# A change to a kernel

A Trainium2 kernel in raw Bass. Each change is traced through the code before it is run; then its result is given, and at the end why.

## The inputs

From the reference program:

~~~python
D_MODEL = 1024
BATCH = 1
SEQ = 512
DEPTH = 2
HEAD_DIM = 64
N_HEADS_A = 8
N_HEADS_B = 8
N_KV_HEADS_B = 2
DILATED_BRANCHES = ((128, 1), (512, 4), (2048, 16))
WINDOW_B = 128
REL_BUCKETS = 32
REL_MAX_DIST = 1024
N_REL_HEADS = N_HEADS_A + N_HEADS_B
D_ATTN_IN = (3 * N_HEADS_A + N_HEADS_B + 2 * N_KV_HEADS_B) * HEAD_DIM
D_ATTN_OUT = (N_HEADS_A + N_HEADS_B) * HEAD_DIM
RWKV_HEAD = 64
RWKV_HEADS = D_MODEL // RWKV_HEAD
DECAY_LORA = 64
AAA_LORA = 64
GATE_LORA = 128
D_FF = 4 * D_MODEL
N_ATTN_LAYERS = (DEPTH + 1) // 2
N_RWKV_LAYERS = DEPTH // 2
NORM_EPS = 1e-6
GN_EPS = 64e-5
NEG_INF = -1e30
F32 = jnp.float32
DEPTH_2 = 1
PLE_DIM = 256
S5_WIDTH = 512
S5_GROUP = 16
S5_GROUPS = S5_WIDTH // S5_GROUP
S5_STATE = 64
S5_DT_MIN = 1e-3
S5_DT_MAX = 1e-1
LRU_WIDTH = 1280
LRU_HEADS = 10
LRU_HEAD_DIM = LRU_WIDTH // LRU_HEADS
LRU_C = 8.0
CONV_WIDTH = 4
IN_COLS = 2 * S5_WIDTH + 2 * LRU_WIDTH + 2 * D_MODEL
_drawn_inputs = setup_inputs
def setup_inputs(seed=0):
    out = dict(first_inputs(seed))
    for name, value in second_inputs(seed + 1).items():
        if name != "x":
            out[name + "_2"] = value
    return out
def setup_inputs(seed=0):
    import zlib
    import numpy as np
    out = dict(_drawn_inputs(seed))
    spreads = {}
    factors = {'attn_sink': 8.0,
     'rk_gn_b': 4.613,
     'rk_w1': 5.709,
     'rk_w2': 6.013,
     's5_a_re_2': 64.0,
     's5_a_im_2': 37.576,
     's5_log_dt_2': 45.056,
     's5_b_re_2': 52.864,
     's5_b_im_2': 54.632,
     's5_c_re_2': 52.768,
     's5_c_im_2': 51.952,
     'conv_b_2': 5.697,
     'lru_b_a_2': 44.761,
     'lru_b_x_2': 8.0,
     'g_post_2': 2.849}
    for name, (base, spread) in spreads.items():
        noise = np.random.default_rng([zlib.crc32(name.encode()), seed]).standard_normal(out[name].shape)
        drawn = base * np.exp(spread * noise) if base else spread * noise
        out[name] = __import__('jax').numpy.asarray(drawn.astype(out[name].dtype))
    for name, factor in factors.items():
        out[name] = (out[name] * factor).astype(out[name].dtype)
    return out
~~~

## The kernel

This version passes the check below. Parts that the changes do not touch are left out, as marked.

~~~python
from contextlib import ExitStack
import numpy as np
import concourse.bass as bass
from concourse import mybir
P = 128
SEQ = 512
D = 1024
DT = D // P
FF = 4 * D
FT = FF // P
HEAD = 64
NORM_EPS = 1e-6
# ... lines 13 to 16 left out
RING = 4
AHEAD = 2
BLOCK = UPB * P
CH = 64
NCH = SEQ // CH
LEVELS = 6
S5W, S5G, S5N = 512, 32, 64
ST = S5G * S5N // P
XT = S5W // P
LRUW = 1280
LT = LRUW // P
# ... lines 28 to 66 left out
FIRST_BLOCK, FIRST_TILE, LAST_TILE, SPLIT_COUNT = plan()
SHAPE = {name: (n, k) for name, n, k in DENSE}
NBLOCKS = len(LAST_TILE)
IN_TILES = ([("s5x", x) for x in range(XT)] + [("lrux", x) for x in range(LT)] + [("gs", x) for x in range(DT)]
            + [("gl", x) for x in range(DT)] + [("s5g", x) for x in range(XT)] + [("lrug", x) for x in range(LT)])
# ... lines 72 to 81 stand in the diff
S5_PAIRS = ST // 2
def s5_in_after(p):
# ... lines 84 to 88 left out
for _name, _n in [("norm_g", 8 * DT), ("mu_prev", 6 * DT), ("mu_next", 6 * DT), ("k_k", DT), ("k_a", DT),
                  ("r_k", DT), ("gn_w", DT), ("gn_b", DT), ("w0", 2 * DT), ("a0", 2 * DT), ("g_pre", DT),
                  ("g_post", DT), ("a_re", ST), ("a_im", ST), ("log_dt", ST), ("s5_d", XT),
                  ("conv_w", CONV * LT), ("conv_b", LT), ("b_a", LT), ("b_x", LT), ("lam", LT),
                  ("sink", 16)]:
    COLS[_name] = _at
    _at += _n
# ... lines 96 to 104 stand in the diff
def constants():
    c = np.zeros((P, NCONST), np.float32)
    def put(name, a):
        c[:, CONSTS[name]:CONSTS[name] + a.shape[1]] = a
# ... lines 109 to 118 left out
    def level(rows_first, l):
# ... lines 120 to 130 left out
def bias_constants():
# ... lines 132 to 136 left out
    onehot = np.zeros((32, 2 * SEQ), np.float32)
# ... lines 138 to 144 left out
def program(nc, t, out):
    ctx = ExitStack()
    with ctx:
# ... lines 148 to 150 left out
        def sem(name):
            if name not in sems:
                sems[name] = ctx.enter_context(nc.semaphore(name))
            return sems[name]
# ... lines 155 to 163 left out
        consts = sb("consts", NCONST)
        sq = sb("sq", 2 * SEQ)
        rstd = sb("rstd", SEQ)
        small = sb("small", 64)
# ... lines 168 to 171 left out
        lines_dram = nc.dram_tensor("bias_lines", [16, 2 * SEQ], F32)
# ... lines 173 to 185 left out
        def bank(b, width=SEQ):
            return ps[:, b * SEQ:b * SEQ + width]
        def tile(buf, i):
            return buf[:, bass.ts(i, SEQ)]
# ... lines 190 to 195 left out
        def const(name, i=0, width=P):
            return consts[:, CONSTS[name] + i * width:CONSTS[name] + (i + 1) * width]
# ... lines 198 to 208 left out
        def derived(at, n=1):
            return der[:, at:at + n]
        wbuf = take(DT * SEQ)
# ... lines 212 to 220 left out
        line_sb, line_const = attnT[0:16, 0:2 * SEQ], attnT[0:16, 2 * SEQ:4 * SEQ]
        rel_sb, onehot = attnT[0:32, 4 * SEQ:4 * SEQ + 16], attnT[0:32, 5 * SEQ:7 * SEQ]
        bias0 = stage0 + (DT + 5 + DT) * SEQ + 4 * 640
        attn_u_hi = take_rounded("attn_u_hi", DT * SEQ)
# ... lines 225 to 230 left out
        mid, mid_lo, mid_hi = take_parts("mid", FT // 2 * SEQ)
        mlp_u_hi = take_rounded("mlp_u_hi", DT * SEQ)
        relu = [take(SEQ) for _ in range(2)]
# ... lines 234 to 236 left out
        rT = wbuf
        kk = take(DT * SEQ)
        kTr = take(DT * SEQ)
# ... lines 240 to 252 left out
        R = [{name: spare.pop(0) for name in SCORES} for _ in range(2)]
# ... lines 254 to 264 left out
        def over_pairs(engine, body):
            def fixed(i):
                return lambda per, c=0: i * per + c
# ... lines 268 to 315 left out
        def tmp(n):
            return arena[:, tmp0 + n * ST:tmp0 + (n + 1) * ST]
        y_ready, y_taken = sem("y_ready"), sem("y_taken")
# ... lines 319 to 321 left out
        def _(sp):
            def stream(first, end):
                b = first
                while b < end:
                    step, m = None, 1
                    while b >= RING and b + RING * (m + 1) <= end:
                        now = [LAST_TILE[b + RING * m + j - RING] for j in range(RING)]
                        was = [LAST_TILE[b + RING * (m - 1) + j - RING] for j in range(RING)]
                        gaps = {x - y for x, y in zip(now, was)}
                        if len(gaps) != 1 or step not in (None, min(gaps)):
                            break
                        step, m = min(gaps), m + 1
                    if m >= 2:
                        with sp.Fori(0, m) as i:
                            for j in range(RING):
                                sp.wait_ge(y_ready, i * step + LAST_TILE[b + j - RING])
                                slot = (b + j) % RING
                                sp.dma_start(ring[:, slot * BLOCK:(slot + 1) * BLOCK],
                                             t["wall"][bass.ds(i * RING + b + j, 1)].rearrange("a p n -> (a p) n")
                                             ).then_inc(landed[slot], 16)
                        b += RING * m
                    else:
                        if b >= RING:
                            sp.wait_ge(y_ready, LAST_TILE[b - RING])
                        slot = b % RING
# ... lines 347 to 359 stand in the diff
                    src = bass.AP(lines_dram, head * (2 * SEQ), [[1, P], [1, SINK_W]])
                    sp.dma_start(bias[2 * half + e], src).then_inc(sem(f"bias_landed_{2 * half + e}"), 16)
            sp.wait_ge(sem("lines_stored"), 16)
            sp.wait_ge(sem("s5c_ready"), 1)
            load_bias(0, 0)
            load_bias(0, 1)
            with sp.Fori(1, 4) as i:
                for half in range(2):
                    sp.wait_ge(sem("s_biased"), i * 16 + (8 * half - 8))
# ... lines 369 to 379 left out
            b0, t0 = FIRST_BLOCK["w_in"], FIRST_TILE["w_in"]
            stream(FIRST_BLOCK["o"], b0 + RING)
            sp.wait_ge(y_ready, t0)
            sp.wait_ge(sem("sq_used"), 9 * DT)
            for n in range(2):
                sp.wait_ge(sem(f"table_stored_{n}"), 16 * ST // 2)
            sp.dma_start(s5b[:, :], t["s5_b"]).then_inc(sem("s5b_landed"), 16)
            def load_table(j):
                if j >= 2:
                    sp.wait_ge(sem("s5_part"), 3 * (j - 1))
                sp.dma_start(s5_table[j % 2], tables_dram[j]).then_inc(sem(f"table_landed_{j % 2}"), 16)
            loads = 0
            for n in range(RING, len(IN_TILES)):
# ... lines 393 to 395 left out
                sp.wait_ge(y_ready, LAST_TILE[b0 + n - RING])
                slot = (b0 + n) % RING
                sp.dma_start(ring[:, slot * BLOCK:(slot + 1) * BLOCK], t["wall"][b0 + n]).then_inc(landed[slot], 16)
            assert loads == ST
# ... lines 400 to 406 stand in the diff
                def product(i, j, x):
                    unit = j * k + x
                    b = b0 + unit // UPB
                    if unit % UPB == 0 or x == 0:
                        if name in SPLIT:
                            pe.wait_ge(sem("weights_split"), i * (per * k // UPB) + SPLIT_COUNT[b])
                        else:
                            rounds = per * k // UPB // RING if steps > 1 else 0
                            pe.wait_ge(landed[b % RING], i * (16 * rounds) + 16 * (b // RING + 1))
# ... lines 416 to 422 stand in the diff
                        nc.tensor.matmul(y, w_hi, high, start=x == 0, stop=False)
                        nc.tensor.matmul(y, w_lo, high, start=False, stop=False)
# ... lines 425 to 435 stand in the diff
                        first = LEAD
                        for x in range(k):
                            lead(x)
                            for j in range(LEAD):
                                if x == 0:
                                    bank_free(i, j)
                                mm = product(i, j, x)
                                if x == k - 1:
                                    mm.then_inc(y_ready, 1)
# ... lines 445 to 450 stand in the diff
                            after(j)
                if steps == 1:
# ... lines 453 to 457 left out
            def mean_square(n, x):
                pe.wait_ge(sem("sq_ready"), DT * n + x + 1)
                if x == 0 and n:
                    pe.wait_ge(sem("rms_ready"), n)
                nc.tensor.matmul(bank(7), const("mean"), square_tile(n, x),
                                 start=x == 0, stop=x == DT - 1).then_inc(sem("sq_used"), 1)
            def tile_before(n):
                return lambda j: mean_square(n, j - 1) if j else None
            def split_tile(n, norm=None):
                def ready(x):
                    if norm is not None:
# ... lines 469 to 483 stand in the diff
                    n = 2 * m + e
# ... lines 485 to 501 left out
            def values(m):
# ... lines 503 to 508 left out
                for x in range(first, end):
                    for e in range(2):
                        at = x * 640 + (i * P if half == 0 else 512) + e * HEAD
                        mm = nc.tensor.matmul(bank(6 + half)[e * HEAD:(e + 1) * HEAD, qi * P:(qi + 1) * P],
# ... lines 513 to 518 left out
            t0, b0 = FIRST_TILE["v"], FIRST_BLOCK["qk"]
            for j in range(5):
                pe.wait_ge(y_taken, t0 + j - 1)
# ... lines 522 to 524 left out
                for tok in range(4):
                    for x in range(DT):
# ... lines 527 to 531 left out
                        nc.tensor.matmul(y, high, w_hi, start=x == 0, stop=False)
                        nc.tensor.matmul(y, high, w_lo, start=False, stop=False)
# ... lines 534 to 539 stand in the diff
                    scores(m + 2)
                turn(2 * m)
                turn(2 * m + 1)
                if m >= 1:
                    values(m - 1)
# ... lines 545 to 551 stand in the diff
                    dense(f"up{n}{part}", lambda x: (tile(mlp_u_hi, x), u_lo_tile(x)), **kw)
                def down(half, **kw):
                    dense(f"down{n}{'ab'[half]}", lambda x: (tile(mid_hi, x), tile(mid_lo, x)), rhs_ready=lambda j, x: (
                        pe.wait_ge(sem("mid_split"), FT * n + FT // 2 * half + x + 1) if j == 0 else None), **kw)
# ... lines 556 to 562 stand in the diff
                mean_square(4, x)
            def head_norm(x):
# ... lines 565 to 567 left out
                nc.tensor.matmul(bank(6 + x % 2), const("head_sum"), sq[:, x % 2 * SEQ:(x % 2 + 1) * SEQ],
                                 start=True, stop=True).then_inc(sem("kk_summed"), 1)
# ... lines 570 to 579 left out
            def each(out, a, alone):
                pe.nop(nofuse=True)
                for c in range(NCH):
                    for e in range(2):
                        rows, at = slice(e * HEAD, (e + 1) * HEAD), slice(c * CH, (c + 1) * CH)
                        mm = nc.tensor.matmul(out[rows, at], a[:, at], alone[e][:, at], start=True, stop=True)
                return mm
            def each_turned(out, a):
                for at in range(0, SEQ, P):
                    mm = nc.tensor.transpose(out[:, at:at + P], a[:, at:at + P], const("ident"))
                return mm
            A, B, C, O = [[bank(4 * d + x) for d in range(2)] for x in range(4)]
# ... lines 592 to 603 left out
                    nc.tensor.matmul(O[d], const("head_mean"), F[d]["al"], start=True, stop=True
                                     ).then_inc(sem("mean_ready"), 1)
# ... lines 606 to 609 left out
                    nc.tensor.matmul(O[d], const("head_sum"), F[d]["kd"], start=True, stop=True
                                     ).then_inc(sem("bonus_ready"), 1)
# ... lines 612 to 615 left out
                    nc.tensor.matmul(O[d], const("head_mean"), F[d]["be"], start=True, stop=True
                                     ).then_inc(sem("var_ready"), 1)
            def pair(parity, n, prev, nxt):
                F = feats[parity]
# ... lines 620 to 622 left out
                    each(A[d], F[d]["be"], R[d]["al_alone"]).then_inc(sem("scores_ready"), 1)
# ... lines 624 to 640 left out
                    each(A[d], F[d]["be"], R[d]["ro_alone"]).then_inc(sem("scores_ready"), 1)
# ... lines 642 to 647 left out
                    each_turned(B[d], F[d]["be"]).then_inc(sem("scores_ready"), 1)
# ... lines 649 to 669 left out
                        each(B[d], R[d]["TT"], R[d]["X_alone"]).then_inc(sem("dt_ready"), 1)
# ... lines 671 to 684 left out
                for j in range(NCH):
                    for d in range(2):
# ... lines 687 to 692 left out
                        for e in range(2):
                            rows = slice(e * HEAD, (e + 1) * HEAD)
                            if j == 0:
                                mm = nc.tensor.matmul(A[d][rows, 0:CH], R[d]["Ma"][:, at], v_alone[e][:, at],
                                                      start=True, stop=True)
                            else:
                                mm = nc.tensor.matmul(A[d][rows, 0:CH], F[d]["al"][:, at], s_alone[j % 2][d][e],
# ... lines 700 to 709 left out
                    for d in range(2):
# ... lines 711 to 717 left out
                        for e in range(2):
                            rows = slice(e * HEAD, (e + 1) * HEAD)
                            mm = nc.tensor.matmul(B[d][rows, 0:CH], R[d]["T"][:, at], w_alone[d][e], start=True, stop=True)
# ... lines 721 to 730 left out
                    for d in range(2):
# ... lines 732 to 736 left out
                        if j < NCH - 1:
                            for e in range(2):
                                rows = slice(e * HEAD, (e + 1) * HEAD)
                                mm = nc.tensor.matmul(C[d][rows, 0:CH], F[d]["be"][:, at], u_alone[d][e],
                                                      start=False, stop=True)
                            mm.then_inc(sem("s_ready_rw"), 1)
                        for e in range(2):
                            rows = slice(e * HEAD, (e + 1) * HEAD)
                            mm = nc.tensor.matmul(O[d][rows, at], u_alone[d][e], R[d]["Mb"][:, at],
# ... lines 746 to 758 left out
            over_pairs(pe, pair)
            out_means(last, feats[(DT - 1) % 2])
# ... lines 761 to 767 stand in the diff
                mean_square(8, x)
            def s5_in(p):
# ... lines 770 to 773 left out
                pe.wait_ge(y_taken, FIRST_TILE["w_in"] + p // 2 + 1)
                for x in range(2):
                    for j in (2 * p, 2 * p + 1):
                        m, rows = j // 4, slice(j % 4 * 32, j % 4 * 32 + 32)
                        mm = nc.tensor.matmul(bank(2 + 2 * (j % 2) + x), s5b[rows, (2 * m + x) * P:(2 * m + x + 1) * P],
                                              tile(s5x, m)[rows, :], start=True, stop=True)
                mm.then_inc(sem("s5_in"), 1)
            def s5_out(p):
# ... lines 782 to 785 left out
                for n in range(4):
                    for j in (2 * p, 2 * p + 1):
# ... lines 788 to 791 left out
                        mm = nc.tensor.matmul(bank(6 + m % 2)[rows, :], w, v, start=n == 0, stop=n == 3)
# ... lines 793 to 800 left out
            dense("w_in", lambda x: (tile(in_u_hi, x), u_lo_tile(x)), lead=split_tile(3), after=s5_slot)
            t0, b0 = FIRST_TILE["lru"], FIRST_BLOCK["lru"]
            for n in range(2 * LT):
                pe.wait_ge(y_taken, t0 + n - 1)
                if n % UPB == 0:
                    b = b0 + n // UPB
                    pe.wait_ge(landed[b % RING], 16 * (b // RING + 1))
                at = ((b0 + n // UPB) % RING) * BLOCK + n % UPB * P
                pe.wait_ge(sem("conv_ready"), n // 2 + 1)
                nc.tensor.matmul(bank((t0 + n) % 2), ring[:, at:at + P], conv[n // 2], start=True, stop=True
                                 ).then_inc(y_ready, 1)
            dense("glu", lambda x: tile(s5x, x),
                  rhs_ready=lambda j, x: pe.wait_ge(sem("gelu_ready"), x + 1) if j == 0 else None)
            dense("w_bs", lambda x: tile(s5g, x),
                  rhs_ready=lambda j, x: pe.wait_ge(sem("s5_gated"), x + 1) if j == 0 else None)
# ... lines 816 to 822 stand in the diff
            dense("gate", lambda x: tile(h, x),
                  rhs_ready=lambda j, x: pe.wait_ge(sem("h_ready"), 4 * DT + x + 1) if j == 0 else None)
        @block.scalar
        def _(act):
            def squares(n, x, src):
                if n % 2 == 0 and x >= 2:
                    act.wait_ge(sem("sq_used"), DT * n + x - 1)
                nc.scalar.activation(square_tile(n, x), src, ACT.Square).then_inc(sem("sq_ready"), 1)
            def split_high(b, i=0, step=0):
                slot = slice(b % RING * BLOCK, (b % RING + 1) * BLOCK)
                act.wait_ge(landed[b % RING], i * (16 * step // RING) + 16 * (b // RING + 1))
                nc.scalar.activation(ring_hi[:, slot], ring[:, slot], ACT.Copy).then_inc(sem("weights_high"), 1)
            def split_u_high(n, u_hi):
# ... lines 836 to 841 stand in the diff
                    act.wait_ge(sem("rstd_ready"), n)
                nc.scalar.activation(rstd[:, :], bank(7), ACT.Sqrt, bias=const("eps", 0, 1)).then_inc(sem("rms_ready"), 1)
            def pre_norm(n):
                for x in range(DT):
                    if n == 0:
                        act.wait_ge(sem("x_loaded"), 16)
                    else:
                        act.wait_ge(sem("h_ready"), (n // 2 - 1) * DT + x + 1)
                    if n in FOLDED:
# ... lines 851 to 888 stand in the diff
            for x in range(5):
                split_high(DT + x + AHEAD)
# ... lines 891 to 923 left out
                    output_high(n // 8 - 1)
# ... lines 925 to 931 stand in the diff
                act.wait_ge(sem("s5_phase"), j + 1)
                if j >= 2:
                    act.wait_ge(sem(f"table_stored_{j % 2}"), 16 * (j // 2))
                nc.scalar.activation(c, a, ACT.Sin, scale=TWO_PI / 2).then_inc(sem("table_step"), 1)
                nc.scalar.activation(sn, a, ACT.Sin, scale=TWO_PI).then_inc(sem("table_step"), 1)
# ... lines 937 to 939 left out
                nc.scalar.activation(c, c, ACT.Copy, scale=-2.0, bias=1.0).then_inc(sem("table_step"), 1)
# ... lines 941 to 950 stand in the diff
                for half, part in enumerate("ab"):
                    b0 = FIRST_BLOCK[f"up{n}{part}"]
                    if half == 0:
                        for j in range(FT // 2):
# ... lines 955 to 957 left out
                    else:
                        with act.Fori(0, 2) as i:
                            for j in range(8):
                                split_high(b0 + j + AHEAD, i, 8)
                                mid_high(FT // 2 + j, i)
# ... lines 963 to 969 stand in the diff
                            nc.scalar.activation(tile(wbuf, x), bank((t0 + x) % 2), ACT.Copy).then_inc(y_taken, 1)
                            if n == 1:
                                for j in (2 * x, 2 * x + 1):
                                    turn_table(j)
# ... lines 974 to 979 stand in the diff
            act.wait_ge(sem("mu_ready"), 1)
            for m, c in enumerate([1, 4, 5, 0, 2, 3]):
                if m >= 2:
                    name = ["lora_w", "lora_a", "lora_g", "r"][m - 2]
                    act.wait_ge(y_ready, FIRST_TILE[name] + SHAPE[name][0])
# ... lines 985 to 1002 left out
            for x in range(DT):
# ... lines 1004 to 1006 left out
                nc.scalar.activation(sq[:, x % 2 * SEQ:(x % 2 + 1) * SEQ], tile(kTr, x), ACT.Square,
                                     scale=col("k_k", x)).then_inc(sem("kk_squared"), 1)
# ... lines 1009 to 1049 left out
                    nc.scalar.activation(F[d]["be"], F[d]["al"], ACT.Square).then_inc(sem("o_squared"), 1)
# ... lines 1051 to 1055 left out
            def pair(parity, n, prev, nxt):
                F, G = feats[parity], feats[1 - parity]
# ... lines 1058 to 1111 left out
            for k in range(4):
                spread(first, feats[0], k)
# ... lines 1114 to 1123 stand in the diff
            for n, (name, x) in enumerate(IN_TILES):
                if 0 < n < len(IN_TILES) - AHEAD:
                    split_high(FIRST_BLOCK["w_in"] + n + AHEAD)
                act.wait_ge(y_ready, t0 + n + 1)
                src = bank((t0 + n) % 2)
                if name == "s5x":
                    nc.scalar.activation(tile(s5x, x), src, ACT.Copy).then_inc(y_taken, 1)
                elif name == "lrux":
                    nc.scalar.activation(lrux[:, x * LPAD + CONV - 1:(x + 1) * LPAD], src, ACT.Copy).then_inc(y_taken, 1)
                elif name in ("gs", "gl"):
                    nc.scalar.activation(tile(gs if name == "gs" else gl, x), src, ACT.Sigmoid).then_inc(y_taken, 1)
# ... lines 1135 to 1192 left out
        def _(dve):
            V_ = nc.vector
            steps = [0]
            def mark(ins):
                steps[0] += 1
                ins.then_inc(sem("param_step"), 1)
            def link(ins):
                mark(ins)
# ... lines 1201 to 1207 stand in the diff
                                        op0=ALU.mult, op1=ALU.mult).then_inc(sem("normed"), 1)
            def pre_norm(n, g, split=None, u_hi=None):
                inverse_root(n)
                for x in range(DT + 2):
                    if x < DT:
                        scaled(g, x, tile(h, x), u_tile(x))
                    if split is not None and x >= 2:
                        dve.wait_ge(sem("u_high"), split * DT + x - 1)
                        V_.tensor_tensor(u_lo_tile(x - 2), u_tile(x - 2), tile(u_hi, x - 2).bitcast(F32), ALU.subtract
                                         ).then_inc(sem("u_split"), 1)
            def post_norm(n, g, buf=wbuf, split=None):
                inverse_root(n)
                for x in range(DT + 2):
# ... lines 1221 to 1226 left out
                    if split is not None and x >= 2:
                        dve.wait_ge(sem("u_high"), split * DT + x - 1)
                        V_.scalar_tensor_tensor(out=u_lo_tile(x - 2), in0=tile(h, x - 2),
# ... lines 1230 to 1241 stand in the diff
            dve.wait_ge(sem("dt_exp"), 1)
            TT, TS, STT = V_.tensor_tensor, V_.tensor_scalar, V_.scalar_tensor_tensor
            TT(derived(X_, ST), cs("a_re", ST), derived(DT_, ST), ALU.mult).then_inc(sem("param_x"), 1)
            link(TT(derived(TH_, ST), cs("a_im", ST), derived(DT_, ST), ALU.mult))
# ... lines 1246 to 1251 left out
            TS(th, th, PI_BELOW, -PI_BELOW, ALU.min, ALU.max).then_inc(sem("s5_angles"), 1)
            dve.wait_ge(sem("s5_angles"), 1)
            link(TS(tmp(4), th, 1.0 / TWO_PI, None, ALU.mult))
# ... lines 1255 to 1260 stand in the diff
            link(V_.reciprocal(tmp(3), tmp(3)))
            link(STT(out=t_, in0=t_, scalar=2.0, in1=tmp(3), op0=ALU.mult, op1=ALU.mult))
# ... lines 1263 to 1288 left out
            link(TT(cout[:, :, 0, :], ca, cb, ALU.subtract))
            link(TT(ca, cin[:, :, 0, :], zim, ALU.mult))
# ... lines 1291 to 1298 stand in the diff
            link(TT(z, z, y, ALU.mult))
            link(TT(z2, z, z, ALU.mult))
            link(TS(acc, z2, 1.0 / 17, 1.0 / 15, ALU.mult, ALU.add))
# ... lines 1302 to 1310 left out
            link(TT(mu0, cs("mu_prev", 6 * DT), cs("mu_next", 6 * DT), ALU.add))
            TS(mu0, mu0, -1.0, 1.0, ALU.mult, ALU.add).then_inc(sem("mu_ready"), 1)
# ... lines 1313 to 1319 stand in the diff
                dve.wait_ge(sem("s_ready"), n + 1)
                if qi == 0:
# ... lines 1322 to 1325 left out
                V_.tensor_tensor_reduce(s_sb[r][:, SINK_AT:SINK_AT + w], bank(score_bank(n), w), bias[2 * half + e][:, at:at + w],
                                        -1.0, 3.0e38, ALU.add, ALU.min, small[:, r:r + 1]).then_inc(sem("s_biased"), 1)
# ... lines 1328 to 1351 left out
            def phase(j):
# ... lines 1353 to 1355 left out
                iota = const("iota", 0, SEQ)
                link(TS(a, iota, der[:, PHH + j:PHH + j + 1], None, ALU.mult))
                link(TS(b, a, ROUND, -ROUND, ALU.add, ALU.add))
                link(TT(a, a, b, ALU.subtract))
                link(STT(out=a, in0=iota, scalar=der[:, PHL + j:PHL + j + 1], in1=a, op0=ALU.mult, op1=ALU.add))
# ... lines 1361 to 1375 stand in the diff
                    if half == 0:
# ... lines 1377 to 1383 stand in the diff
                    if n == 1 and half == 0:
                        for j in range(ST):
                            phase(j)
                t0 = FIRST_TILE[f"down{n}b"]
                for x in range(DT):
                    dve.wait_ge(y_ready, t0 + x + 1)
                    TT(tile(wbuf, x), tile(wbuf, x), bank((t0 + x) % 2), ALU.add).then_inc(y_taken, 1)
# ... lines 1391 to 1419 left out
            def features(n, F, ends_at, step):
                if step == 0:
                    for d in range(2):
                        r = F[d]
                        dve.wait_ge(sem("z_taken"), n(6, 1 + d))
                        src, dst = (r["al"], r["ro"]) if d == 0 else (r["al"][:, ::-1], r["ro"][:, ::-1])
                        V_.tensor_tensor_scan(dst, const("carry", 0, SEQ), src, 0.0, ALU.mult, ALU.add
                                              ).then_inc(sem("decay_scanned"), 1)
# ... lines 1428 to 1474 left out
            def pair(parity, n, prev, nxt):
                F, G = feats[parity], feats[1 - parity]
# ... lines 1477 to 1685 left out
                        G.tensor_tensor(r["be"], r["be"], pair_tile(kk, n), ALU.mult).then_inc(sem("rate_kk"), 1)
# ... lines 1687 to 1689 left out
                        G.tensor_tensor(r["be"], r["be"], r["ka"], ALU.mult).then_inc(sem("be_ready"), 1)
# ... lines 1691 to 1705 left out
                    G.tensor_tensor(chunks(R[d]["TT"]), chunks(R[d]["L"]), mask("level", d * LEVELS), ALU.mult
                                    ).then_inc(sem("tt_masked"), 1)
                for d in range(2):
                    pool.wait_ge(sem("tt_masked"), n(2, d + 1))
                    G.tensor_tensor(chunks(R[d]["TT"]), chunks(R[d]["TT"]), eye, ALU.add).then_inc(sem("tt_started"), 1)
# ... lines 1711 to 1734 left out
                G.tensor_tensor(tile(gs, x), tile(gs, x), tile(gl, x), ALU.add).then_inc(sem("merged"), 1)
# ... lines 1736 to 1758 left out
    w_in = units(a["w_in_2"][0])
# ... lines 1760 to 1765 left out
    half = FF // 2
    for n in range(2):
        for part, at in (("a", slice(0, half)), ("b", slice(half, FF))):
# ... lines 1769 to 1777 left out
        half = slice(64 * d, 64 * d + 64)
# ... lines 1779 to 1801 left out
    onehot, lines = bias_constants()
# ... lines 1803 to 1815 left out
~~~

## The check

Each version is built for the chip and then run in the instruction-level simulator with its race detector on. The run must end, and the outputs must be finite and agree with the reference within bounds. A version can fail by a data race, a semaphore race, a deadlock, NaN or inf, wrong values, a read of memory that it has not written, or a refusal by the build. The simulator fills memory that was never written with NaN and refuses most reads of bytes that still belong to an earlier tile.

## Change 1, to the kernel above

~~~diff
--- before.py
+++ after.py
@@ -72,10 +72,6 @@
 IN_COLUMN = {"s5x": 0, "s5g": XT, "lrux": 2 * XT, "lrug": 2 * XT + LT, "gs": 2 * XT + 2 * LT, "gl": 2 * XT + 2 * LT + DT}
 FOLDED = (2, 6)
 LEAD = 2
-def y_bank(name, j):
-    if name in ("up0a", "up1a") and LEAD <= j < 2 * LEAD:
-        return j
-    return (FIRST_TILE[name] + j) % 2
 def normed_before(n):
     return DT * (n - sum(f < n for f in FOLDED))
 GATED = 2 * DT + XT + LT
@@ -96,9 +92,9 @@
 NCOLS = _at
 CONSTS = {}
 _at = 0
-for _name, _n in [("mean", P), ("head_sum", P), ("head_mean", P), ("ident", P), ("iota", SEQ), ("carry", SEQ),
+for _name, _n in [("eps", 4), ("mean", P), ("head_sum", P), ("head_mean", P), ("ident", P), ("iota", SEQ), ("carry", SEQ),
                   ("eye", CH), ("incl", 2 * CH), ("strict", 2 * CH), ("level_n", 2 * CH),
-                  ("level", 2 * LEVELS * CH), ("eps", 4)]:
+                  ("level", 2 * LEVELS * CH)]:
     CONSTS[_name] = _at
     _at += _n
 NCONST = _at
@@ -347,13 +343,16 @@
                         sp.dma_start(ring[:, slot * BLOCK:(slot + 1) * BLOCK], t["wall"][b]).then_inc(landed[slot], 16)
                         b += 1
             sp.dma_start(h[:, :], t["x"]).then_inc(sem("x_loaded"), 16)
-            sp.dma_start(consts[:, :], t["consts"]).then_inc(sem("consts_loaded"), 16)
+            first_consts = CONSTS["head_sum"]
+            sp.dma_start(consts[:, 0:first_consts], t["consts"][:, 0:first_consts]).then_inc(sem("consts_loaded"), 16)
             sp.dma_start(cols[:, :], t["cols"]).then_inc(sem("cols_loaded"), 16)
+            stream(0, RING)
             sp.dma_start(rel_sb, t["rel_table"]).then_inc(sem("rel_loaded"), 16)
             sp.dma_start(onehot, t["onehot"]).then_inc(sem("onehot_loaded"), 16)
             sp.dma_start(line_const, t["lines"]).then_inc(sem("line_const_loaded"), 16)
             sp.dma_start(s5_in, t["s5_c"]).then_inc(sem("s5_c_loaded"), 16)
-            stream(0, FIRST_BLOCK["attn_out"] + RING)
+            sp.dma_start(consts[:, first_consts:NCONST], t["consts"][:, first_consts:NCONST]).then_inc(sem("more_consts_loaded"), 16)
+            stream(RING, FIRST_BLOCK["attn_out"] + RING)
             def load_bias(i, half):
                 for e in range(2):
                     head = i * 2 + e if half == 0 else i + 8 + 4 * e
@@ -400,7 +399,7 @@
             stream(FIRST_BLOCK["lru"], NBLOCKS)
         @block.tensor
         def _(pe):
-            def dense(name, rhs, steps=1, rhs_ready=None, after=None, lead=None):
+            def dense(name, rhs, steps=1, rhs_ready=None, after=None, lead=None, midway=None):
                 n, k = SHAPE[name]
                 per = n // steps
                 b0, t0 = FIRST_BLOCK[name], FIRST_TILE[name]
@@ -416,7 +415,7 @@
                     if rhs_ready is not None:
                         rhs_ready(j, x)
                     at = (b % RING) * BLOCK + unit % UPB * P
-                    y = bank(y_bank(name, j))
+                    y = bank((t0 + j) % 2)
                     if name in SPLIT:
                         high, low = rhs(x)
                         w_hi, w_lo = ring_hi[:, at:at + P], ring_lo[:, at:at + P]
@@ -425,11 +424,8 @@
                         return nc.tensor.matmul(y, w_hi, low, start=False, stop=x == k - 1)
                     return nc.tensor.matmul(y, ring[:, at:at + P], rhs(x), start=x == 0, stop=x == k - 1)
                 def bank_free(i, j):
-                    if y_bank(name, j) >= 2:
-                        return
-                    before = 2 * LEAD if y_bank(name, 2) == 2 and LEAD <= j < 3 * LEAD else 2
-                    if t0 + j >= before:
-                        pe.wait_ge(y_taken, i * per + (t0 + j - before + 1))
+                    if t0 + j >= 2:
+                        pe.wait_ge(y_taken, i * per + (t0 + j - 1))
                 def step(i):
                     first = 0
                     if lead is not None:
@@ -445,6 +441,8 @@
                     for j in range(first, per):
                         bank_free(i, j)
                         for x in range(k):
+                            if midway is not None and x == k // 2:
+                                midway(j)
                             mm = product(i, j, x)
                         mm.then_inc(y_ready, 1)
                         if after is not None:
@@ -469,15 +467,15 @@
                         mean_square(norm, x)
                     pe.wait_ge(sem("u_split"), DT * n + x + 1)
                 return ready
+            pe.wait_ge(sem("consts_loaded"), 16)
+            for x in range(DT):
+                mean_square(0, x)
             pe.wait_ge(sem("rel_loaded"), 16)
             pe.wait_ge(sem("onehot_loaded"), 16)
             for half in range(2):
-                mm = nc.tensor.matmul(bank(5 + half)[0:16, :], rel_sb, onehot[:, half * SEQ:(half + 1) * SEQ],
+                mm = nc.tensor.matmul(bank(4 + half)[0:16, :], rel_sb, onehot[:, half * SEQ:(half + 1) * SEQ],
                                       start=True, stop=True)
             mm.then_inc(sem("lines_ready"), 1)
-            pe.wait_ge(sem("consts_loaded"), 16)
-            for x in range(DT):
-                mean_square(0, x)
             dense("qk", lambda x: (tile(attn_u_hi, x), u_lo_tile(x)), lead=split_tile(0))
             def scores(m):
                 for e in range(2):
@@ -534,6 +532,7 @@
                         mm = nc.tensor.matmul(y, low, w_hi, start=False, stop=x == DT - 1)
                 mm.then_inc(y_ready, 1)
             pe.wait_ge(y_taken, FIRST_TILE["attn_out"])
+            pe.wait_ge(sem("more_consts_loaded"), 16)
             scores(1)
             for m in range(UNITS // 2):
                 if m + 2 < UNITS // 2:
@@ -545,7 +544,7 @@
             values(UNITS // 2 - 1)
             dense("attn_out", lambda x: (tile(attnT_hi, x), tile(attnT_lo, x)),
                   rhs_ready=lambda j, x: pe.wait_ge(sem("attn_split"), 2 * (x % 4) + x // 4 + 1) if j == 0 else None,
-                  after=tile_before(1))
+                  midway=tile_before(1))
             mean_square(1, DT - 1)
             def mlp(n, first_norm):
                 def up(part, **kw):
@@ -556,7 +555,7 @@
                 up("a", lead=split_tile(n + 1, first_norm))
                 down(0, steps=4)
                 up("b", steps=2)
-                down(1, after=tile_before(first_norm + 1))
+                down(1, midway=tile_before(first_norm + 1))
                 mean_square(first_norm + 1, DT - 1)
             mlp(0, 2)
             for x in range(DT):
@@ -761,7 +760,7 @@
             out_bonus(last, feats[(DT - 1) % 2])
             out_variances(last, feats[(DT - 1) % 2])
             pe.wait_ge(sem("pair_done"), DT)
-            dense("o", lambda x: tile(rT, x), after=tile_before(5))
+            dense("o", lambda x: tile(rT, x), midway=tile_before(5))
             mean_square(5, DT - 1)
             mlp(1, 6)
             for x in range(DT):
@@ -816,7 +815,7 @@
             dense("w_bl", lambda x: tile(lrug, x),
                   rhs_ready=lambda j, x: pe.wait_ge(sem("lru_gated"), x + 1) if j == 0 else None)
             dense("w_out", lambda x: tile(gs, x),
-                  rhs_ready=lambda j, x: pe.wait_ge(sem("merged"), x + 1) if j == 0 else None, after=tile_before(9))
+                  rhs_ready=lambda j, x: pe.wait_ge(sem("merged"), x + 1) if j == 0 else None, midway=tile_before(9))
             mean_square(9, DT - 1)
             pe.wait_ge(sem("p_loaded"), 16)
             dense("ple", lambda x: pT[:, x * SEQ:(x + 1) * SEQ])
@@ -836,6 +835,8 @@
                 for x in range(DT):
                     act.wait_ge(sem("normed"), normed_before(n) + x + 1)
                     nc.scalar.activation(tile(u_hi, x), u_tile(x), ACT.Copy).then_inc(sem("u_high"), 1)
+            def load_root():
+                nc.scalar.activation(small[:, 50:51], const("eps", 3, 1), ACT.Sqrt)
             def root_mean(n):
                 act.wait_ge(sem("sq_used"), DT * (n + 1))
                 if n:
@@ -851,38 +852,49 @@
                         g = col("norm_g", n * DT + x)
                         nc.scalar.activation(tile(mlp_u_hi, x), tile(h, x), ACT.Copy, scale=g).then_inc(sem("u_high"), 1)
                     squares(n, x, tile(h, x))
-                root_mean(n)
-            def take_out(name, n, dst=wbuf, splits=False):
+                if n not in FOLDED:
+                    root_mean(n)
+            def take_out(name, n, dst=wbuf, splits=0, splits_next=False):
                 for x in range(DT):
-                    if splits and x + AHEAD < DT:
+                    if splits_next and x >= DT - AHEAD:
+                        split_high(FIRST_BLOCK[name] + x + AHEAD)
+                    if splits and x + AHEAD < DT + splits:
                         split_high(FIRST_BLOCK[name] + x + AHEAD)
                     act.wait_ge(y_ready, FIRST_TILE[name] + x + 1)
                     squares(n, x, bank((FIRST_TILE[name] + x) % 2))
                     nc.scalar.activation(tile(dst, x), bank((FIRST_TILE[name] + x) % 2), ACT.Copy).then_inc(y_taken, 1)
+                    if x == DT - 2:
+                        load_root()
                 root_mean(n)
             def take_tile(name, x, dst, func=ACT.Copy, **kw):
                 act.wait_ge(y_ready, FIRST_TILE[name] + x + 1)
                 nc.scalar.activation(dst, bank((FIRST_TILE[name] + x) % 2), func, **kw).then_inc(y_taken, 1)
+            act.wait_ge(sem("x_loaded"), 16)
+            for x in range(3):
+                squares(0, x, tile(h, x))
             act.wait_ge(sem("cols_loaded"), 16)
-            act.wait_ge(sem("consts_loaded"), 16)
             nc.scalar.activation(derived(DT_, ST), cols[:, COLS["log_dt"]:COLS["log_dt"] + ST], ACT.Exp
                                  ).then_inc(sem("dt_exp"), 1)
+            for x in range(3, DT):
+                squares(0, x, tile(h, x))
+                if x < 3 + AHEAD + 1:
+                    split_high(x - 3)
+            act.wait_ge(sem("consts_loaded"), 16)
+            root_mean(0)
+            split_u_high(0, attn_u_hi)
             act.wait_ge(sem("s5_angles"), 1)
             nc.scalar.activation(derived(MAG, ST), derived(X_, ST), ACT.Exp).then_inc(sem("s5_exp"), 1)
             nc.scalar.activation(tmp(0), derived(X_, ST), ACT.Tanh, scale=0.5).then_inc(sem("s5_exp"), 1)
+            act.wait_ge(sem("lam_abs"), 1)
+            nc.scalar.activation(tmp(10)[:, 0:LT], tmp(9)[:, 0:LT], ACT.Exp, scale=-1.0).then_inc(sem("lam_exp"), 1)
             nc.scalar.activation(tmp(1), derived(TH_, ST), ACT.Sin).then_inc(sem("s5_exp"), 1)
             nc.scalar.activation(tmp(2), derived(TH_, ST), ACT.Sin, scale=0.5).then_inc(sem("s5_exp"), 1)
-            act.wait_ge(sem("lam_abs"), 1)
-            nc.scalar.activation(tmp(10)[:, 0:LT], tmp(9)[:, 0:LT], ACT.Exp, scale=-1.0).then_inc(sem("lam_exp"), 1)
-            act.wait_ge(sem("lines_summed"), 2)
-            act.dma_start(lines_dram[:, :], line_sb).then_inc(sem("lines_stored"), 16)
-            pre_norm(0)
-            for b in range(AHEAD + 1):
-                split_high(b)
-            split_u_high(0, attn_u_hi)
             for x in range(DT):
                 if x:
                     split_high(x + AHEAD)
+                if x == 2:
+                    act.wait_ge(sem("lines_summed"), 2)
+                    act.dma_start(lines_dram[:, :], line_sb).then_inc(sem("lines_stored"), 16)
                 act.wait_ge(y_ready, FIRST_TILE["qk"] + x + 1)
                 nc.scalar.activation(by_block(tile(qT, x))[:, :, ::-1], by_block(bank((FIRST_TILE["qk"] + x) % 2)), ACT.Copy,
                                      scale=float(HEAD) ** -0.5).then_inc(y_taken, 1)
@@ -925,7 +937,7 @@
             turned(UNITS - 2)
             turned(UNITS - 1)
             output_high(7)
-            take_out("attn_out", 1, splits=True)
+            take_out("attn_out", 1, splits=AHEAD)
             def turn_table(j):
                 a, cs = turn_a[j % 2], turn_cs[j % 2]
                 c, sn = cs[:, 0:SEQ], cs[:, SEQ:2 * SEQ]
@@ -941,10 +953,13 @@
                 act.wait_ge(sem("table_step"), 4 * j + 4)
                 act.dma_start(tables_dram[j], cs).then_inc(sem(f"table_stored_{j % 2}"), 16)
             def mlp(n, first_norm):
-                for b in range(AHEAD + 1):
-                    split_high(FIRST_BLOCK[f"up{n}a"] + b)
+                split_high(FIRST_BLOCK[f"up{n}a"] + AHEAD)
                 pre_norm(first_norm)
                 def mid_high(j, i=0):
+                    t0 = FIRST_TILE[f"up{n}{'ab'[j // (FT // 2)]}"] + j % (FT // 2)
+                    act.wait_ge(y_ready, i * 8 + (t0 + 1))
+                    act.wait_ge(y_taken, i * 8 + (t0 - 1))
+                    nc.scalar.activation(relu[j % 2], bank(t0 % 2), ACT.Relu).then_inc(sem("relu_ready"), 1)
                     act.wait_ge(sem("mid_ready"), i * 8 + (n * FT + j + 1))
                     at = bass.ds(i * (8 * SEQ) + j % (FT // 2) * SEQ, SEQ)
                     nc.scalar.activation(mid_hi[:, at], mid[:, at], ACT.Copy).then_inc(sem("mid_high"), 1)
@@ -963,7 +978,7 @@
                     t0, b0 = FIRST_TILE[f"down{n}{part}"], FIRST_BLOCK[f"down{n}{part}"]
                     for x in range(DT):
                         for b in range(b0 + 2 * x + AHEAD, b0 + 2 * x + 2 + AHEAD):
-                            if half == 0 or b < b0 + 2 * DT:
+                            if half == 0 or n == 1 or b < b0 + 2 * DT:
                                 split_high(b)
                         if half == 0:
                             act.wait_ge(y_ready, t0 + x + 1)
@@ -974,6 +989,8 @@
                         else:
                             act.wait_ge(y_taken, t0 + x + 1)
                             squares(first_norm + 1, x, tile(wbuf, x))
+                            if x == DT - 2:
+                                load_root()
                 root_mean(first_norm + 1)
             mlp(0, 2)
             pre_norm(4)
@@ -1114,10 +1131,9 @@
             over_pairs(act, pair)
             out_squares(last, feats[(DT - 1) % 2])
             out_deviations(last, feats[(DT - 1) % 2])
-            take_out("o", 5, kTr)
+            take_out("o", 5, kTr, splits_next=True)
             mlp(1, 6)
-            for b in range(AHEAD + 1):
-                split_high(FIRST_BLOCK["w_in"] + b)
+            split_high(FIRST_BLOCK["w_in"] + AHEAD)
             pre_norm(8)
             split_u_high(8, in_u_hi)
             t0 = FIRST_TILE["w_in"]
@@ -1201,7 +1217,7 @@
                 dve.wait_ge(sem("param_step"), steps[0])
             def inverse_root(n):
                 dve.wait_ge(sem("rms_ready"), n + 1)
-                V_.reciprocal(rstd[:, :] if n in FOLDED else bank(6), rstd[:, :]).then_inc(sem("rstd_ready"), 1)
+                V_.reciprocal(bank(6), rstd[:, :]).then_inc(sem("rstd_ready"), 1)
                 dve.wait_ge(sem("rstd_ready"), n + 1)
             def scaled(g, x, src, dst):
                 V_.scalar_tensor_tensor(out=dst, in0=src, scalar=col(g[0], g[1] + x), in1=bank(6),
@@ -1230,12 +1246,6 @@
                                                 scalar=col("norm_g", (n + 1) * DT + x - 2),
                                                 in1=tile(mlp_u_hi, x - 2).bitcast(F32), op0=ALU.mult, op1=ALU.subtract
                                                 ).then_inc(sem("u_split"), 1)
-            dve.wait_ge(sem("line_const_loaded"), 16)
-            dve.wait_ge(sem("lines_ready"), 1)
-            for half in range(2):
-                at = slice(half * SEQ, (half + 1) * SEQ)
-                V_.tensor_tensor(line_sb[:, at], bank(5 + half)[0:16, :], line_const[:, at], ALU.add
-                                 ).then_inc(sem("lines_summed"), 1)
             dve.wait_ge(sem("cols_loaded"), 16)
             def cs(name, n):
                 return cols[:, COLS[name]:COLS[name] + n]
@@ -1255,6 +1265,15 @@
             link(TS(tmp(5), tmp(4), ROUND12, None, ALU.add))
             link(TS(derived(PHH, ST), tmp(5), -ROUND12, None, ALU.add))
             link(TT(derived(PHL, ST), tmp(4), derived(PHH, ST), ALU.subtract))
+            lam, y, z, z2, acc = cs("lam", LT), tmp(10)[:, 0:LT], tmp(11)[:, 0:LT], tmp(12)[:, 0:LT], tmp(13)[:, 0:LT]
+            STT(out=tmp(9)[:, 0:LT], in0=lam, scalar=-1.0, in1=lam, op0=ALU.mult, op1=ALU.max).then_inc(sem("lam_abs"), 1)
+            pre_norm(0, ("norm_g", 0), 0, attn_u_hi)
+            dve.wait_ge(sem("line_const_loaded"), 16)
+            dve.wait_ge(sem("lines_ready"), 1)
+            for half in range(2):
+                at = slice(half * SEQ, (half + 1) * SEQ)
+                V_.tensor_tensor(line_sb[:, at], bank(4 + half)[0:16, :], line_const[:, at], ALU.add
+                                 ).then_inc(sem("lines_summed"), 1)
             dve.wait_ge(sem("s5_exp"), 4)
             t_, sin_, sh_ = tmp(0), tmp(1), tmp(2)
             link(TS(tmp(3), t_, -1.0, 1.0, ALU.mult, ALU.add))
@@ -1291,8 +1310,6 @@
             link(TT(cb, cin[:, :, 1, :], zre, ALU.mult))
             link(TT(ca, ca, cb, ALU.add))
             link(TS(cout[:, :, 1, :], ca, -1.0, None, ALU.mult))
-            lam, y, z, z2, acc = cs("lam", LT), tmp(10)[:, 0:LT], tmp(11)[:, 0:LT], tmp(12)[:, 0:LT], tmp(13)[:, 0:LT]
-            STT(out=tmp(9)[:, 0:LT], in0=lam, scalar=-1.0, in1=lam, op0=ALU.mult, op1=ALU.max).then_inc(sem("lam_abs"), 1)
             dve.wait_ge(sem("lam_exp"), 1)
             link(TS(z, y, 2.0, None, ALU.add))
             link(V_.reciprocal(z, z))
@@ -1313,7 +1330,6 @@
             link(TS(der[:, OMKA:OMKA + DT], cs("k_a", DT), -1.0, 1.0, ALU.mult, ALU.add))
             link(TS(small[:, 24:32], cols[:, COLS["sink"] + 8:COLS["sink"] + 16], -1.0, None, ALU.mult))
             V_.tensor_copy(small[:, 40:41], der[:, OMKA:OMKA + 1]).then_inc(sem("s5c_ready"), 1)
-            pre_norm(0, ("norm_g", 0), 0, attn_u_hi)
             def biased(n):
                 i, half, qi, e = unit(n)
                 r, w = n % 4, key_width(n)
@@ -1361,15 +1377,16 @@
                 link(TS(b, a, ROUND, -ROUND, ALU.add, ALU.add))
                 TT(a, a, b, ALU.subtract).then_inc(sem("s5_phase"), 1)
             def mlp(n, first_norm, g):
+                dve.wait_ge(sem("sq_used"), DT * (first_norm + 1))
+                TS(rstd[:, :], bank(7), NORM_EPS, None, ALU.add).then_inc(sem("rms_ready"), 1)
                 inverse_root(first_norm)
                 def middle(part, j, i=0):
                     t0, done = FIRST_TILE[f"up{n}{part}"], n * FT + "ab".index(part) * FT // 2
                     at = bass.ds(i * (8 * SEQ) + j * SEQ, SEQ)
-                    dve.wait_ge(y_ready, i * 8 + (t0 + j + 1))
-                    TT(relu[j % 2], bank(y_bank(f"up{n}{part}", j)), rstd[:, :], ALU.mult).then_inc(y_taken, 1)
+                    dve.wait_ge(sem("relu_ready"), i * 8 + (done + j + 1))
+                    TT(mid[:, at], bank((t0 + j) % 2), relu[j % 2], ALU.mult).then_inc(y_taken, 1)
                     dve.wait_ge(y_taken, i * 8 + (t0 + j + 1))
-                    STT(out=mid[:, at], in0=relu[j % 2], scalar=0.0, in1=relu[j % 2], op0=ALU.max, op1=ALU.mult
-                        ).then_inc(sem("mid_ready"), 1)
+                    TT(mid[:, at], mid[:, at], bank(6), ALU.mult).then_inc(sem("mid_ready"), 1)
                     dve.wait_ge(sem("mid_high"), i * 8 + (done + j + 1))
                     TT(mid_lo[:, at], mid[:, at], mid_hi[:, at].bitcast(F32), ALU.subtract).then_inc(sem("mid_split"), 1)
                 for half, part in enumerate("ab"):
@@ -1377,7 +1394,6 @@
                         for j in range(FT // 2):
                             middle(part, j)
                     else:
-                        dve.wait_ge(y_taken, FIRST_TILE[f"up{n}b"])
                         with dve.Fori(0, 2) as i:
                             for j in range(8):
                                 middle(part, j, i)
~~~

### Trace

1. Hunks in order.
- `y_bank` removed; dense tiles use PSUM bank `(t0 + j) % 2`.
- `eps` moves to the front of `consts`; the constants arrive in two DMAs, columns 0:132 (4+128) on `consts_loaded` and the rest on `more_consts_loaded`. `stream(0, RING)` moves earlier.
- `dense` gains `midway`; `bank_free` is simplified.
- PE runs `mean_square(0, x)` first; the line matmuls move from banks 5,6 to 4,5.
- PE waits `more_consts_loaded` before `scores(1)`; attn_out, down b, o and w_out use `midway`.
- ACT: `load_root` writes `small[:, 50:51]`; no `root_mean` for norms 2 and 6; early splits of next-layer weights; startup reordered; `mid_high` now makes `relu[j % 2]` and `relu_ready`.
- DVE: `inverse_root` always writes bank 6; lines and `pre_norm(0)` reordered around the S5 parameters; `lam_abs` earlier; `mlp` folds 1/(ms+eps); one `y_taken` wait removed.

2. Constants. Does anyone read the late part unguarded? `mean` and `eps` lie in columns 0:132. PE waits `consts_loaded` before `mean_square(0, 0)`, ACT before `root_mean(0)`. `const("eps", 3, 1)` is column 3, inside the first DMA. `ident` is first seen in `turn`, after the new PE wait. `iota` in `phase` (mlp 1), `carry` and the pool masks come after attention, behind PE results. Closed for the printed readers. The contents of eps column 3 are left out; only a scratch column receives its root, and no printed line reads that.

3. Startup order, looking for a cycle. ACT `squares(0, 2)` waits `sq_used` ≥ 1, which PE gives after x and the first constants. Then `dt_exp` frees DVE, which produces `s5_angles` and `lam_abs` and enters `pre_norm(0)`, waiting `rms_ready` ≥ 1. ACT finishes squares 3..7; at x = 3, 4, 5 it splits blocks 0, 1, 2, which `stream(0, RING)` has loaded without a wait. `root_mean(0)` and `split_u_high` follow with no dependence on later DVE work. DVE then adds the lines and reaches `dve.wait_ge(sem("s5_exp"), 4)`; ACT supplies those four before the qk drain. At qk x = 2 ACT waits `lines_summed` ≥ 2, which DVE gives before `s5_exp`. PE made `lines_ready` before qk. No cycle.

4. Banks 4 and 5. Could scores overwrite the lines before DVE reads them? PE waits `y_taken` at `FIRST_TILE["attn_out"]` before `scores(1)`, and ACT's third qk drain follows `lines_summed` ≥ 2. The exact place of `scores(0)` and `score_bank` are left out, but any qk tile from j = 4 on already needs `y_taken` ≥ 3 and therefore the sum. Bank 6, used by `inverse_root(0)`, is no longer touched by the lines.

5. Do S5 temporaries collide with the moved work? `tmp(9)` and `tmp(10)` now live from early on, across S5 code whose lines are partly left out; visible earlier use is `tmp(0)` to `tmp(5)`. `tmp0`, `u_tile` and the place of `s5_in` are also unseen. `load_bias` still waits `lines_stored` and `s5c_ready`, which guards bias space against S5 work. The remaining overlap cannot be decided from print.

6. `midway`. At tile j, x = k//2, PE runs `mean_square(n, j - 1)` and waits `sq_ready` ≥ DT·n + j. For attn_out j = 1: ACT at x = 0 splits block 2 (landed with no need of tile 1), waits tile 0, squares, copies. Middle, j = 4: ACT at x = 3 splits block 5, whose load needs tile 1. Last, j = 7: ACT at x = 6 splits block 8, whose load needs tile 4. Nothing needs tile j itself. Norms 1, 3, 5, 7, 9 are odd, so `squares` has no `sq_used` wait. Bank 7 differs from the open accumulation in bank 0 or 1, so `start=` clears only bank 7 bits; the Trainium skill's PSUM page gives the zero region as that one bank.

7. Early splits. attn_out with `splits=2`: x = 6, 7 split blocks 8, 9, up0a's first two; mlp then splits only +2. For "o", `splits_next` at x = 6, 7 gives the same. For down1b, x = 7 splits b0+16 and b0+17, the first two of w_in; the stream reaches `FIRST_BLOCK["w_in"] + RING`, and their loads need down tile 6, which completes because `squares(7, 5)` came at x = 5. Then w_in+2 follows, and the loop starts at +3. Block order and counts agree.

8. Folded norm. DVE waits `sq_used` ≥ 24 (or 56), writes `rstd` = ms + eps, raises `rms_ready`, and the reciprocal fills bank 6. Then relu(y)·y·1/(ms+eps) equals relu(y·r)² with r² = 1/(ms+eps). Values agree. `mean_square(3, 0)` waits `rms_ready` ≥ 3, so bank 7 is not overwritten early. ACT's next root waits `rstd_ready` ≥ 3, after the reciprocal's read. `rms_ready` alternates engines: DVE's third increment follows its wait for ACT's second, and ACT's fourth follows `rstd_ready`. Ordered.

9. The relu chain. j = 0: ACT waits `y_ready` t0+1, writes `relu[0]`; DVE waits `relu_ready` done+1, multiplies, raises `y_taken`, then multiplies by bank 6 and raises `mid_ready`; ACT copies. j = 2: ACT waits `y_taken` ≥ t0+1 (base t0 of the part), so `relu[0]` is free. Last of b, i = 1, j = 7: `relu_ready` done+16, `y_ready` 8+t0+8; bank parity survives because 8 is even. Each DVE multiply takes one PSUM input, which the Trainium skill's PSUM page requires. ACT's read of a bank ends before DVE reads it, since `relu_ready` is its completion; PE waits `y_taken` before rewriting it. DVE writes `mid` in part b only after up-b's `y_ready`, which follows down a on PE, so an alias with `mid_lo` would also be covered.

10. The removed `dve.wait_ge(y_taken, FIRST_TILE up b)`. Could DVE's first up-b increment come before ACT's last down-a increment? DVE now needs `relu_ready`, issued by ACT after that copy; the Trainium skill's tensor-engine page calls ACT strict FIFO, and engine-attached updates fire on completion. ACT's own wait, `y_taken` ≥ t0-1, does not cover the last copy, so the FIFO carries it. `take_out` into `rms_ready` already crosses engines in that form. This is the thinnest ordering printed, but it holds.

11. `load_root` repeats writes to one column on one engine, with `sq_used` waits on later ACT squares between them. No other printed line uses column 50.

12. Weighing. No fault follows from printed lines. The riskiest access is ACT's Relu read of `bank(t0 % 2)` beside DVE, closed by `dve.wait_ge(sem("relu_ready"), ...)`. Residual doubt lies in unseen aliases of S5 temporaries and in step 10. The forecast is a pass.

Verdict before the run: it passes the check (chance of passing: 80 in 100).

### Result

The version passed the check. It also gave the right result on a Trainium2 chip.

## Why change 1 passed

A near version failed with a semaphore race:

~~~text
SemaphoreRace: PE (I-920) waits for semaphore $107 consts_loaded >= 16, which can be met by SP (I-63) (incremented it to 16) and also by SP (I-73) (incremented it to 32): on hardware the wait may pass after either.
~~~

From that version to this one:

~~~diff
--- before.py
+++ after.py
@@ -352,5 +352,5 @@
             sp.dma_start(line_const, t["lines"]).then_inc(sem("line_const_loaded"), 16)
             sp.dma_start(s5_in, t["s5_c"]).then_inc(sem("s5_c_loaded"), 16)
-            sp.dma_start(consts[:, first_consts:NCONST], t["consts"][:, first_consts:NCONST]).then_inc(sem("consts_loaded"), 16)
+            sp.dma_start(consts[:, first_consts:NCONST], t["consts"][:, first_consts:NCONST]).then_inc(sem("more_consts_loaded"), 16)
             stream(RING, FIRST_BLOCK["attn_out"] + RING)
             def load_bias(i, half):
@@ -533,5 +533,5 @@
                 mm.then_inc(y_ready, 1)
             pe.wait_ge(y_taken, FIRST_TILE["attn_out"])
-            pe.wait_ge(sem("consts_loaded"), 32)
+            pe.wait_ge(sem("more_consts_loaded"), 16)
             scores(1)
             for m in range(UNITS // 2):
~~~

The constants used to arrive in one DMA; the change splits them, so the weak place is how the two arrivals are told apart. Here `consts[:, 0:first_consts]` raises `consts_loaded` and `consts[:, first_consts:NCONST]` raises `more_consts_loaded`. Each semaphore has one DMA adding 16, so PE's `pe.wait_ge(sem("consts_loaded"), 16)` before `mean_square(0, x)` can be met only by the columns it reads, and `pe.wait_ge(sem("more_consts_loaded"), 16)` before `scores(1)` only by the rest.

The near version let both DMAs raise `consts_loaded` and had PE wait for 32 before `scores(1)`. The message names the result: PE's wait for 16 "can be met by SP (I-63) (incremented it to 16) and also by SP (I-73) (incremented it to 32)". Nothing held the second DMA back until PE had passed that wait, or until the first DMA had raised the count to 16.

The rule is in the message, and the DMA skill page gives the hardware reason: a DMA's engines finish independently, an intermediate count does not say which bytes have landed, and two DMAs in flight on one semaphore can fill each other's count. The two hunks shown remove exactly that sharing. The remaining reordering also passed; in the folded norm, `relu_ready` orders ACT's bank read before DVE's.

The trace in hindsight. Steps 1 and 2 decided it: together they name both semaphores, the column range 0:132 and PE's two waits. They did not state that one shared count would race, which is what the near version shows. Step 10 holds: it asks about up b's first tile (j = 16), where t0-1 is one less than `FIRST_TILE` of up b, so ACT's order carries the last copy. From the second tile (j = 17) on, t0-1 reaches `FIRST_TILE` of up b, the very count in the removed DVE wait. Steps 4 and 5 rest partly on left-out lines (`score_bank`, `tmp0`, `u_tile`); the passes settle those doubts for this run.

To carry over. When one DMA is split into two that may be in flight together and a consumer waits for the first part alone, check that each part raises its own semaphore rather than one shared count with waits at 16 and 32.
